# A change to a kernel

A Trainium2 kernel in raw Bass. Each change is traced through the code before it is run; then its result is given, and at the end why.

## The inputs

From the reference program:

~~~python
D_MODEL = 1024
BATCH = 1
SEQ = 1024
DEPTH = 1
DEC_BATCH = 8
DEC_SEQ = 16
PAST_LEN = 1024
CHUNK = 64
D_RNN = 1024
N_LRU_BLOCKS = 16
LRU_BLOCK = D_RNN // N_LRU_BLOCKS
CONV_W = 4
LRU_C = 8.0
SB_HEADS = 4
SB_HEAD_DIM = 128
SB_WIDTH = SB_HEADS * SB_HEAD_DIM
Q_BLOCK = 128
KEY_BLOCK = 128
ML_HEADS = 4
ML_QK_DIM = 64
ML_V_DIM = 128
ML_QK_WIDTH = ML_HEADS * ML_QK_DIM
ML_V_WIDTH = ML_HEADS * ML_V_DIM
N_BRANCH = 3
N_EXPERTS = 32
TOP_K = 4
D_FF = 512
SWIGLU_LIMIT = 7.0
SWIGLU_ALPHA = 1.702
MAX_GROUP_BLOCK = 1024
D_PLE = 256
DN_ALPHA = (2 * DEPTH) ** 0.25
DN_BETA = (8 * DEPTH) ** -0.25
LN_EPS = 1e-5
IN_WIDTHS = (D_RNN, D_RNN, SB_WIDTH, SB_WIDTH, SB_WIDTH, ML_QK_WIDTH, ML_QK_WIDTH,
             ML_V_WIDTH, ML_V_WIDTH, ML_HEADS, ML_HEADS, N_BRANCH * D_MODEL)
N_IN = sum(IN_WIDTHS)
F_GATE_OFF = sum(IN_WIDTHS[:10])
F32 = jnp.float32
kernel_name = 'hybrid_streaming_encoder_step'
~~~

The reference program's inputs, by name, type and shape:

~~~text
x_prompt: float32 [1, 1024, 1024]
x_sample: float32 [8, 16, 1024]
cache_sb_k: float32 [1, 8, 1024, 4, 128]
cache_sb_v: float32 [1, 8, 1024, 4, 128]
state_conv: float32 [1, 8, 3, 1024]
state_lru: float32 [1, 8, 1024]
state_mlstm_c: float32 [1, 8, 4, 64, 128]
state_mlstm_n: float32 [1, 8, 4, 64]
state_mlstm_m: float32 [1, 8, 4]
p_prompt: float32 [1, 1, 1024, 256]
p_sample: float32 [1, 8, 16, 256]
w_in: float32 [1, 1024, 8200]
b_in: float32 [1, 8200]
conv_w: float32 [1, 4, 1024]
conv_b: float32 [1, 1024]
lru_wr: float32 [1, 16, 64, 64]
lru_br: float32 [1, 1024]
lru_wi: float32 [1, 16, 64, 64]
lru_bi: float32 [1, 1024]
lru_lambda: float32 [1, 1024]
ml_norm_g: float32 [1, 512]
w_pa: float32 [1, 1024, 1024]
w_pb: float32 [1, 512, 1024]
w_pc: float32 [1, 512, 1024]
w_out: float32 [1, 1024, 1024]
ln1_g: float32 [1, 1024]
ln1_b: float32 [1, 1024]
router_w: float32 [1, 1024, 32]
router_b: float32 [1, 32]
exp_w1: float32 [1, 32, 1024, 1024]
exp_b1: float32 [1, 32, 1024]
exp_w2: float32 [1, 32, 512, 1024]
exp_b2: float32 [1, 32, 1024]
ple_w: float32 [1, 256, 1024]
ple_gate_w: float32 [1, 1024, 1024]
ple_gate_b: float32 [1, 1024]
ln2_g: float32 [1, 1024]
ln2_b: float32 [1, 1024]
~~~

## The kernel

This version passes the check below. Parts that the changes do not touch are left out, as marked.

~~~python
from contextlib import ExitStack, contextmanager
import numpy as np
import concourse.bass as bass
from concourse import mybir
F32 = mybir.dt.float32
I32 = mybir.dt.int32
U32 = mybir.dt.uint32
F32R = mybir.dt.float32r
ALU = mybir.AluOpType
ACT = mybir.ActivationFunctionType
AX_X = mybir.AxisListType.X
P = 128
D = 1024
DT = D // P
TP = 1024
NB, LS = 8, 16
TS = NB * LS
T = TP + TS
NT = T // P
# ... lines 20 to 28 left out
NE, TOPK, FF = 32, 4, 512
FT = FF // P
# ... lines 31 to 39 left out
SLOTS = 192
NSLOT = T * TOPK + NE * SLOTS
MAXBLK = NSLOT // SLOTS
# ... lines 43 to 48 left out
    def sem(name):
        owned.append(nc.alloc_semaphore(name))
        return owned[-1]
# ... lines 52 to 64 left out
        lo = ctx.enter_context(nc.sbuf_tensor("w_stream_low", [P, self.WR * 512], F32R, side="right"))
        self.raw, self.hi, self.lo = (t[:].rearrange("p (s n) -> p s n", n=512) for t in (raw, hi, lo))
        self.a_raw, self.a_hi, self.a_lo = (t[:, 0:3 * DT * P].rearrange("p (s k c) -> p s k c", s=3, k=DT)
                                            for t in (raw, hi, lo))
        sem = ctx.enter_context(stage_semaphores(nc))
# ... lines 70 to 118 left out
def stage_front(nc, g, x_hi, x_lo, stream):
    with ExitStack() as ctx:
        sem = ctx.enter_context(stage_semaphores(nc))
        x = ctx.enter_context(nc.sbuf_tensor("x_tokens", [P, NT, D], F32))
        rows = ctx.enter_context(nc.sbuf_tensor("vector_rows", [P, P], F32))
# ... lines 124 to 136 left out
        turned = sem("x_turned")
# ... lines 138 to 153 left out
        def part(t, n):
# ... lines 155 to 159 left out
        def _(sp):
            xp = g.x_prompt[0].rearrange("(i p) d -> i p d", p=P)
            for i in range(NT):
                sp.dma_start(x[:, i, :], xp[i] if i < NT - 1 else g.x_sample.rearrange("b t d -> (b t) d")
                             ).then_inc(x_in[i], 16)
                if i == 2:
                    for dst, src in loads:
                        sp.dma_start(dst, src).then_inc(rows_in, 16)
# ... lines 168 to 172 left out
        def _(pool):
            pool.memset(g.ident[:], 0.0).then_inc(filled, 1)
            pool.wait_ge(filled, 1)
            pool.affine_select(out=g.ident[:], in_=g.ident[:], compare_op=ALU.not_equal, fill=1.0,
                               base=0, pattern=[[-1, P]], channel_multiplier=1).then_inc(ident_ready, 1)
# ... lines 178 to 185 left out
            pool.affine_select(out=g.tri_neg[:], in_=g.tri_neg[:], compare_op=ALU.is_ge, fill=0.0,
                               base=0, pattern=[[-1, P]], channel_multiplier=1)
            pool.affine_select(out=g.tri_before[:], in_=g.tri_before[:], compare_op=ALU.is_ge, fill=0.0,
                               base=-1, pattern=[[1, P]], channel_multiplier=-1)
            pool.affine_select(out=g.strict[:], in_=g.strict[:], compare_op=ALU.is_ge, fill=0.0,
                               base=-1, pattern=[[1, P]], channel_multiplier=-1)
            pool.affine_select(out=g.strict_s[:], in_=g.strict_s[:], compare_op=ALU.is_ge, fill=0.0,
                               base=-1, pattern=[[1, P]], channel_multiplier=-1).then_inc(masks, 1)
            pool.affine_select(out=g.causal[:], in_=g.causal[:], compare_op=ALU.is_ge, fill=NEG,
                               base=0, pattern=[[1, P]], channel_multiplier=-1)
            pool.affine_select(out=g.causal_s[:], in_=g.causal_s[:], compare_op=ALU.is_ge, fill=NEG,
                               base=0, pattern=[[1, P]], channel_multiplier=-1).then_inc(masks, 1)
            pool.affine_select(out=g.sel[:], in_=g.sel[:], compare_op=ALU.not_equal, fill=1.0,
                               base=0, pattern=[[-1, H], [0, P]], channel_multiplier=1)
            pool.wait_ge(masks, 2)
            for tile, fill in ((g.strict_s, 0.0), (g.causal_s, NEG)):
                view = tile[:].rearrange("s (b t) -> s b t", t=LS)
                pool.affine_select(out=view, in_=view, compare_op=ALU.is_ge, fill=fill, base=0,
                                   pattern=[[-LS, NB], [0, LS]], channel_multiplier=1)
        @block.tensor
        def _(pe):
            pe.wait_ge(ident_ready, 1)
            for n, (i, q) in enumerate(units):
# ... lines 209 to 214 left out
                last.then_inc(turned, 1)
                if n == 9:
                    pe.wait_ge(rows_in, 16 * len(loads))
                    nc.tensor.transpose(g.bank[6][:, 0:P], rows[:], g.ident[:]).then_inc(row_turned, 1)
# ... lines 219 to 223 left out
        def _(act):
            for n in range(len(units)):
                act.wait_ge(turned, n + 1)
                nc.scalar.copy(part(x_hi, n), bank(n)).then_inc(high, 1)
# ... lines 228 to 260 left out
def stage_lru(nc, g, x_hi, x_lo, stream):
    order = [("x", 0)] + [piece for m in range(DT) for piece in (("x", m + 1), ("g", m)) if piece[1] < DT]
    at = {piece: n for n, piece in enumerate(order)}
    with ExitStack() as ctx:
        sem = ctx.enter_context(stage_semaphores(nc))
        def sb(name, shape, dt=F32):
            return ctx.enter_context(nc.sbuf_tensor(name, shape, dt))
# ... lines 268 to 406 left out
        def _(act):
# ... lines 408 to 420 left out
            def gate_tanh(m):
                for c, (lo, hi) in enumerate(CHUNKS3):
# ... lines 423 to 427 left out
                    for half in range(2):
                        rows, src = slice(64 * half, 64 * half + 64), slice(64 - 64 * half, 128 - 64 * half)
# ... lines 430 to 553 left out
def stage_ml_project(nc, g, x_hi, x_lo, turn, m, stream):
    NBK, R = 6, 3
# ... lines 556 to 558 left out
    with ExitStack() as ctx:
        sem = ctx.enter_context(stage_semaphores(nc))
        def sb(name, shape, dt=F32):
            return ctx.enter_context(nc.sbuf_tensor(name, shape, dt))
# ... lines 563 to 572 left out
        spare = k_tok[0:H].rearrange("h i d -> h (i d)")
# ... lines 574 to 601 left out
        turned = sem("g_turned")
# ... lines 603 to 683 left out
        def _(pe):
# ... lines 685 to 704 left out
            def turn_gates():
# ... lines 706 to 711 left out
                last.then_inc(turned, 1)
# ... lines 713 to 715 left out
                last.then_inc(turned, 1)
# ... lines 717 to 771 left out
        def _(dve):
# ... lines 773 to 825 left out
            dve.wait_ge(turned, 2)
# ... lines 827 to 847 left out
        def _(act):
            def gate_rows(q):
                act.wait_ge(gate_prod, q + 1)
                for c, (lo, hi) in enumerate(GATE_PARTS[q]):
                    for a, row in enumerate((ig, fg)):
                        part = 32 * a
# ... lines 854 to 905 left out
        sem = ctx.enter_context(stage_semaphores(nc))
        def sb(name, shape, dt=F32):
            return ctx.enter_context(nc.sbuf_tensor(name, shape, dt))
# ... lines 909 to 1039 left out
        sem = ctx.enter_context(stage_semaphores(nc))
# ... lines 1041 to 1043 left out
        p, half, par = self.units[u]
# ... lines 1045 to 1054 left out
def stage_sb_prompt(nc, g, qT, kT, v_tok, cache):
    units = [(h, qb) for h in range(H) for qb in (4, 3, 5, 2, 6, 1, 7, 0)]
    N, LAG, R, WR = len(units), 3, 4, 4
    groups = [(n, lo, min(lo + 4, qb + 1)) for n, (h, qb) in enumerate(units) for lo in range(0, qb + 1, 4)]
    group_of = [[i for i, (m, lo, hi) in enumerate(groups) if m == n] for n in range(N)]
    with ExitStack() as ctx:
        sem = ctx.enter_context(stage_semaphores(nc))
        def sb(name, shape):
            return ctx.enter_context(nc.sbuf_tensor(name, shape, F32))
# ... lines 1064 to 1145 left out
        def _(pool):
            for n, (h, qb) in enumerate(units):
                pool.wait_ge(sig_ready, n + 1)
                for tile, fill in ((stay, 1.0), (w, 0.0)):
                    part = tile[:, n % R, qb * P:(qb + 1) * P]
                    last = pool.affine_select(out=part, in_=part, compare_op=ALU.is_ge, fill=fill, base=-1,
                                              pattern=[[-1, P]], channel_multiplier=1)
                last.then_inc(masked, 1)
        @block.vector
        def _(dve):
            one = g.ones[:, 0:1]
            def scan(n):
                keys = (units[n][1] + 1) * P
                part = stay[:, n % R, 0:keys][:, ::-1]
# ... lines 1160 to 1174 left out
def stage_sb_sample(nc, g, qT, k_new, v_new, cache):
# ... lines 1176 to 1178 left out
    F, U, KR, VR = len(phases), len(units), cache.KR, cache.VR
    HW = HALF * P
    with ExitStack() as ctx:
        sem = ctx.enter_context(stage_semaphores(nc))
        def sb(name, shape):
            return ctx.enter_context(nc.sbuf_tensor(name, shape, F32))
# ... lines 1185 to 1233 left out
        def _(pool):
# ... lines 1235 to 1241 left out
            pool.affine_select(out=seg[:], in_=seg[:], compare_op=ALU.is_ge, fill=0.0, base=0,
                               pattern=[[-LS, NB]], channel_multiplier=1).then_inc(zeroed, 1)
            pool.wait_ge(zeroed, 3)
            pool.affine_select(out=seg[:], in_=seg[:], compare_op=ALU.is_ge, fill=0.0, base=LS - 1,
                               pattern=[[LS, NB]], channel_multiplier=-1).then_inc(seg_ready, 1)
            pool.memset(y_rows[:], 0.0).then_inc(zeroed, 1)
        @block.tensor
        def _(pe):
# ... lines 1250 to 1314 left out
            nc.tensor.transpose(g.bank[6][:, 0:P], g.strict_s[:], g.ident[:]).then_inc(mask_turned, 1)
# ... lines 1316 to 1386 left out
        def _(dve):
            one = g.ones[:, 0:1]
            def scan(f):
                p, half = phases[f]
                lo, hi = half * HW, (half + 1) * HW
                part = stay[:, p % 2, lo:hi][:, ::-1]
# ... lines 1393 to 1421 left out
            def new_left():
# ... lines 1423 to 1432 left out
                for p in range(G):
                    part = stay_new[:, p, ::-1]
# ... lines 1435 to 1462 left out
def stage_mlstm(nc, g, m, ycT, load_ahead):
    U, S_IN, E_M, G_W = range(4)
    A = HD + 1
    with ExitStack() as ctx:
        sem = ctx.enter_context(stage_semaphores(nc))
        def sb(name, shape):
            return ctx.enter_context(nc.sbuf_tensor(name, shape, F32))
# ... lines 1470 to 1558 left out
        def _(pool):
# ... lines 1560 to 1563 left out
            pool.affine_select(out=seg[:], in_=seg[:], compare_op=ALU.is_ge, fill=0.0, base=0,
                               pattern=[[-LS, NB]], channel_multiplier=1).then_inc(filled, 1)
            pool.wait_ge(filled, 3)
            pool.affine_select(out=seg[:], in_=seg[:], compare_op=ALU.is_ge, fill=0.0, base=LS - 1,
                               pattern=[[LS, NB]], channel_multiplier=-1).then_inc(filled, 1)
# ... lines 1569 to 1701 left out
        def _(dve):
# ... lines 1703 to 1767 left out
            for i in range(NT):
                for h in range(H):
                    part = hc[:, i, h * P:(h + 1) * P]
# ... lines 1771 to 1775 left out
        def sb(name, shape):
            return ctx.enter_context(nc.sbuf_tensor(name, shape, F32))
# ... lines 1778 to 1783 left out
        self.src = ((g.w_pa, DT, 0), (g.w_pb, H, 0), (g.w_pc, H, H))
# ... lines 1785 to 1793 left out
        for half in range(2):
# ... lines 1795 to 1811 left out
        half, k = divmod(n, DT)
        sp.dma_start(self.w[:, n % self.WR, :], self.source[:, k, half * 512:(half + 1) * 512]
                     ).then_inc(self.w_in[n % self.WR], 16)
def stage_mix(nc, g, mixT, yb, yc, early, out_early):
# ... lines 1816 to 1822 stand in the diff
            return ctx.enter_context(nc.sbuf_tensor(name, shape, dt))
        x_hi = sb("xT_chunk_high", [P, DT, CHUNK3], F32R)
# ... lines 1825 to 1832 left out
        sig = sb("gate_sigmoid", [P, RING, CHUNK3])
# ... lines 1834 to 1849 left out
        Y_PARTS = {0: (0, yb, 0), 1: (H, yc, 0), DT: (0, xa, 0), 2 * DT: (H, xa, H)}
# ... lines 1851 to 1870 left out
        def _(pe):
            for n, (c, r, m) in enumerate(units):
                if n >= NSET:
                    pe.wait_ge(mul_ready, n - NSET + 1)
# ... lines 1875 to 1895 left out
        def _(act):
# ... lines 1897 to 1903 left out
            def y_high_part(n):
                c = n // U
                to, src, first = Y_PARTS[n % U]
# ... lines 1907 to 1909 left out
                for k in range(H):
                    nc.scalar.copy(y_hi[:, to + k, :], src[:, first + k, cols]).then_inc(y_high, 1)
# ... lines 1912 to 1921 left out
            for n, (c, r, m) in enumerate(units):
# ... lines 1923 to 1930 left out
                if n >= RING:
                    act.wait_ge(mul_ready, n - RING + 1)
                    if adds(n - RING + 1):
                        act.wait_ge(add_ready, adds(n - RING + 1))
# ... lines 1935 to 1939 left out
        def _(dve):
# ... lines 1941 to 1945 left out
            def y_low_part(n):
                c = n // U
                to, src, first = Y_PARTS[n % U]
# ... lines 1949 to 1988 left out
def stage_out(nc, g, mixT, x1T, early, load_ahead):
    R, WR = 3, OutInputs.WR
    w, w_in = early.w, early.w_in
    pieces = [(half, k) for half in range(2) for k in range(DT)]
    with ExitStack() as ctx:
        sem = ctx.enter_context(stage_semaphores(nc))
        def sb(name, shape, dt=F32):
            return ctx.enter_context(nc.sbuf_tensor(name, shape, dt))
# ... lines 1997 to 2023 left out
        turned = sem("o_turned")
# ... lines 2025 to 2029 left out
        def _(sp):
# ... lines 2031 to 2034 left out
            for i in range(NT):
                if i >= R:
                    sp.wait_ge(x1_out[i % R], 16 * (i // R))
                    sp.wait_ge(turned, 2 * (i - R + 1))
                src = xp[i] if i < NT - 1 else g.x_sample.rearrange("b t d -> (b t) d")
                sp.dma_start(x[:, i % R, :], src).then_inc(x_in[i % R], 16)
                if i == 0:
                    for a, v in enumerate((g.ln1_g, g.ln1_b)):
                        sp.dma_start(norm[:, a, :], v.broadcast_to([P, D])).then_inc(norm_in, 16)
# ... lines 2044 to 2046 left out
        def _(pe):
            def turn(i):
# ... lines 2049 to 2052 left out
                for half in range(2):
# ... lines 2054 to 2059 left out
                    last.then_inc(turned, 1)
# ... lines 2061 to 2079 left out
        def _(dve):
# ... lines 2081 to 2094 left out
            for i in range(NT):
                s = i % R
                dve.wait_ge(x_in[s], 16 * (i // R + 1))
                for half in range(2):
                    n = 2 * i + half
                    part = x[:, s, half * 512:(half + 1) * 512]
# ... lines 2101 to 2122 left out
        def _(act):
            def move(i):
                for half in range(2):
                    n = 2 * i + half
                    act.wait_ge(turned, n + 1)
# ... lines 2128 to 2170 left out
        def sb(name, shape):
            return ctx.enter_context(nc.sbuf_tensor(name, shape, F32))
# ... lines 2173 to 2179 left out
        half, k = n // PIECES, n % PIECES
# ... lines 2181 to 2184 left out
        rows = self.g.p_prompt[0, 0, i * P:(i + 1) * P, :] if i < NT - 1 else self.g.p_sample[0].rearrange(
            "b t d -> (b t) d")
# ... lines 2187 to 2194 left out
def stage_route(nc, g, x1T, early):
    R = 3
    rw, rb, wr, p_tok, rw_in, w_in, p_in = (early.rw, early.rb, early.wr, early.p_tok, early.rw_in, early.w_in,
                                            early.p_in)
    with ExitStack() as ctx:
        sem = ctx.enter_context(stage_semaphores(nc))
        def sb(name, shape, dt=F32):
            return ctx.enter_context(nc.sbuf_tensor(name, shape, dt))
        cmp = sb("block_compare", [P, MAXBLK, NE])
# ... lines 2204 to 2218 left out
        before = sb("picked_before_tile", [P, NT + 1, NE])
        blocks = sb("blocks", [P, 4, NE])
        gsum = sb("gate_sum", [P, NT, 1])
        dest_f = sb("dest_f", [P, NT * TOPK])
        bid = sb("block_ids", [P, MAXBLK])
        ctl_f = sb("control_f", [P, 1 + MAXBLK])
        code = sb("pick_tokens_gates", [P, NT, TOPK, 2], I32)
        dest = sb("pick_slots", [P, NT * TOPK], I32)
        fill = sb("unused_slots", [P, NSLOT // 64, 2], I32)
# ... lines 2228 to 2231 left out
        bg = sb("ple_gate_bias", [P, D])
        pT_hi = sb("pT_high", [P, 2, T], F32R)
        pT_lo = sb("pT_low", [P, 2, T], F32R)
# ... lines 2235 to 2240 stand in the diff
        x_high = sem("t_x_high")
        x_split = sem("t_x_split")
# ... lines 2243 to 2269 left out
        scattered = sem("t_scattered")
# ... lines 2271 to 2281 left out
        def _(sp):
# ... lines 2283 to 2286 left out
                sp.dma_start(x1[:, n % R, :], g.x1_d[i * P:(i + 1) * P, half * 512:(half + 1) * 512]
                             ).then_inc(x1_in[n % R], 16)
# ... lines 2289 to 2294 stand in the diff
            sp.dma_start(g.table_d.rearrange("(p c) o -> p (c o)", p=64), fill[0:64].rearrange("p c o -> p (c o)")
                         ).then_inc(fill_out, 16)
# ... lines 2297 to 2299 left out
            for i in range(3, NT):
                sp.wait_ge(p_turned, (i - 3) // 2 + 1)
# ... lines 2302 to 2307 stand in the diff
            pool.wait_ge(b2_clear, 1)
            pool.memset(b2_p[:].bitcast(F32), 0.0).then_inc(b2_clear, 1)
# ... lines 2310 to 2312 left out
            pool.memset(fill[:, :, 1], 0).then_inc(ids_ready, 1)
            pool.iota(code[:, :, :, 0], pattern=[[P, NT], [0, TOPK]], base=0, channel_multiplier=1)
# ... lines 2315 to 2320 stand in the diff
            pool.wait_ge(gates_kept, 1)
            pool.wait_ge(w_split, 2 * PIECES)
            for i in range(NT):
                for k in range(TOPK):
                    c = i * TOPK + k
                    pool.indirect_dma_start(
                        out=g.table_d, out_offset=bass.IndirectOffsetOnAxis(ap=dest[:, c:c + 1], axis=0),
                        in_=code[:, i, k, :], in_offset=None).then_inc(scattered, 16)
            pool.wait_ge(scattered, 16 * NT * TOPK)
        @block.tensor
        def _(pe):
# ... lines 2332 to 2354 left out
            for i in range(NT):
# ... lines 2356 to 2358 left out
                for k in range(2):
                    last = nc.tensor.transpose(g.bank[6 + i // 2 % 2][:, (k * 2 + i % 2) * P:(k * 2 + i % 2 + 1) * P],
                                               p_tok[:, i % 3, k * P:(k + 1) * P], g.ident[:])
                if i % 2 or i == NT - 1:
                    last.then_inc(p_turned, 1)
                if i == 3:
                    pe.wait_ge(logit_moved, 3)
                    for j in range(NT):
# ... lines 2367 to 2372 stand in the diff
                    pe.wait_ge(mul_ready, n - 1)
                gate, proj = g.bank[2 + 2 * (n % 2)], g.bank[3 + 2 * (n % 2)]
                for k in range(PIECES):
# ... lines 2376 to 2379 left out
                    else:
                        if k == DT and half == 0:
                            pe.wait_ge(p_moved, i // 2 + 1)
                        hi, lo = (part[:, k - DT, i * P:(i + 1) * P] for part in (pT_hi, pT_lo))
# ... lines 2384 to 2388 left out
                        last.then_inc(w_free, 1)
# ... lines 2390 to 2395 stand in the diff
                                     start=True, stop=True).then_inc(rank_prod, 1)
                    turn_gates()
# ... lines 2398 to 2403 stand in the diff
                i, half = units[n]
# ... lines 2405 to 2443 left out
            for n, (i, half) in enumerate(units):
# ... lines 2445 to 2454 left out
                if n == 0:
                    for half in range(2):
# ... lines 2457 to 2459 left out
                        act.dma_start(g.residual_d[T + P:T + SLOTS, cols],
                                      pT_hi[0:SLOTS - P, half, 0:512].bitcast(F32)).then_inc(pad_out, 16)
# ... lines 2462 to 2465 left out
        def _(dve):
# ... lines 2467 to 2487 left out
            def add_residual(n):
# ... lines 2489 to 2498 left out
                part = x1[:, n % R, :]
# ... lines 2500 to 2541 left out
            nblk, upto, base, one = (blocks[:, a, :] for a in range(4))
            def count_blocks():
# ... lines 2544 to 2557 left out
                link(nc.vector.tensor_tensor(base, upto, nblk, ALU.subtract))
                link(nc.vector.tensor_scalar(base, base, float(SLOTS), None, ALU.mult))
            def place():
                link(nc.vector.tensor_tensor(rank[:], rank[:], base.unsqueeze(1).broadcast_to([P, NT, NE]), ALU.add))
                for k in range(TOPK):
# ... lines 2563 to 2566 left out
            def set_control():
                link(nc.vector.tensor_tensor(cmp[:], upto.unsqueeze(1).broadcast_to([P, MAXBLK, NE]),
                                             bid[:].unsqueeze(2).broadcast_to([P, MAXBLK, NE]), ALU.is_le))
                link(nc.vector.tensor_reduce(ctl_f[:, 1:], cmp[:], AX_X, ALU.add))
                link(nc.vector.tensor_scalar(ctl_f[:, 1:], ctl_f[:, 1:], float(NE - 1), None, ALU.min))
                link(nc.vector.tensor_scalar(bid[:, 0::2], bid[:, 0::2], upto[:, NE - 1:NE], None, ALU.is_lt))
# ... lines 2573 to 2578 stand in the diff
            rows_low(1)
            for c in range(5):
                n = min(2, NT - 2 * c)
                part = slice(2 * c * P, (2 * c + n) * P)
                dve.wait_ge(p_high, c + 1)
# ... lines 2584 to 2589 stand in the diff
                if n + 2 < len(units):
                    rows_low(n + 2)
# ... lines 2592 to 2596 left out
                    count_blocks()
                if n == 4:
# ... lines 2599 to 2604 stand in the diff
    HF = FF // 2
    GLU_LIMIT = float(np.float32(7.0 / (1.0 + np.exp(-1.702 * 7.0))))
    OUTS = ((6, 1, 0), (7, 1, 1), (4, 0, 0), (5, 0, 1))
    with ExitStack() as ctx:
        sem = ctx.enter_context(stage_semaphores(nc))
        def sb(name, shape, dt=F32):
            return ctx.enter_context(nc.sbuf_tensor(name, shape, dt))
        w1 = sb("expert_w1", [P, 2, DT, 2, HF])
        w2 = sb("expert_w2", [P, FT, D])
        w1_lo = sb("expert_w1_low", [P, 2, DT, 2, HF], F32R)
# ... lines 2615 to 2627 stand in the diff
        xgT = sb("slot_rowsT", [P, 2, DT, 2, SLOTS], F32R)
        hid = sb("gate_and_up", [P, 2, 2, SLOTS])
        low = sb("low_part_and_bias", [P, 2, 2, SLOTS])
        act_t = sb("expert_act", [P, 2, SLOTS])
        act_p = sb("expert_act_parts", [P, FT, 2 * SLOTS], F32R)
# ... lines 2633 to 2656 stand in the diff
        t_high = sem("e_t_high")
        t_moved = sem("e_t_moved")
# ... lines 2659 to 2687 left out
        def expert_of(eng, n):
            return eng.value_load(g.ctl[0:1, bass.ds(n + 1, 1)], min_val=0, max_val=NE - 1)
# ... lines 2690 to 2692 left out
        def _(sp):
            def load_w1(e, pair):
                src = g.exp_w1[0][bass.ds(e, 1)].rearrange("o (k p) n -> p (o k) n", p=P)
                for part in range(2):
                    lo = part * FF + pair * HF
                    sp.dma_start(w1[:, pair, :, part, :], src[:, :, lo:lo + HF]).then_inc(w1_in[pair], 16)
# ... lines 2699 to 2711 stand in the diff
            e = expert_of(sp, 1)
            sp.wait_ge(w1_split, 2)
            load_w1(e, 0)
            sp.wait_ge(w1_all_split, 1)
            load_w1(e, 1)
            def step(n, par, ahead):
# ... lines 2718 to 2721 left out
                if ahead == 2:
                    e2 = expert_of(sp, n + 2)
                    sp.wait_ge(w1_split, 3 * n + 5)
                    load_w1(e2, 0)
                    sp.wait_ge(w1_all_split, n + 2)
                    load_w1(e2, 1)
            each_block(sp, step)
        @block.gpsimd
        def _(pool):
            def wait(semaphore, value):
                pool.wait_ge(semaphore, value)
                pool.nop().then_inc(waits_passed, 1)
            def gather(n):
                pool.tensor_copy(idx[:], table[:, bass.ds(n, 1), 0:2].rearrange("p o r -> p (o r)")
                                 ).then_inc(idx_ready, 1)
                wait(idx_ready, n + 1)
                for r, (lo, rows) in enumerate(ROWS):
                    pool.indirect_dma_start(
                        out=xg[0:rows, r, :], out_offset=None, in_=g.x1_d,
                        in_offset=bass.IndirectOffsetOnAxis(ap=idx[0:rows, r:r + 1], axis=0)
                    ).then_inc(xg_in, 16)
            def keep_codes(n):
                pool.tensor_copy(out_idx[:], table[:, bass.ds(n, 1), 2:4].rearrange("p o r -> p (o r)")
                                 ).then_inc(codes_kept, 1)
                wait(codes_kept, n + 1)
            def w1_last_low_part(m):
                wait(w1_high, 4 * m + FT)
                pool.tensor_tensor(w1_chunk(w1_lo, FT - 1), w1_chunk(w1, FT - 1),
                                   w1_chunk(w1_hi, FT - 1).bitcast(F32), ALU.subtract).then_inc(w1_last_split, 1)
# ... lines 2751 to 2768 stand in the diff
            def step(n, par, ahead):
                if ahead:
                    wait(t_ready, 4 * n + 8)
                    if ahead == 2:
                        gather(n + 2)
                    w1_last_low_part(n + 1)
                keep_codes(n)
                wait(y_free, 4 * n + 8)
                for r, (lo, rows) in enumerate(ROWS):
                    pool.indirect_dma_start(
                        out=g.residual_d, out_offset=bass.IndirectOffsetOnAxis(ap=out_idx[0:rows, r:r + 1], axis=0),
                        in_=y[0:rows, r, :], in_offset=None, compute_op=ALU.add).then_inc(y_out, 16)
                wait(y_out, 32 * n + 32)
# ... lines 2782 to 2784 left out
        def _(pe):
            def turn_rows(m, q):
                pe.wait_ge(xg_in, 32 * m + 32)
                pe.wait_ge(t_moved, 4 * m + q + 1)
                for k in range(2):
                    for r, (lo, rows) in enumerate(ROWS):
                        f = 2 * q + k
                        last = nc.tensor.transpose(
                            g.bank[q % 2][:, (2 * k + r) * P:(2 * k + r + 1) * P],
                            xg[:, r, f * P:(f + 1) * P], g.ident[:])
# ... lines 2795 to 2812 stand in the diff
                n4 = 4 * n
                for f in range(FT):
                    if f < FT - 1:
# ... lines 2816 to 2821 left out
                    for part in range(2):
                        out = g.bank[2 + f % 2 * 2 + part]
                        for k in range(DT):
                            if f == 0 and part == 0 and k % 2 == 0:
                                pe.wait_ge(t_moved, n4 + k // 2 + 3)
                            hi, lo = (w1_chunk(tile, f)[:, k, part, :] for tile in (w1_hi, w1_lo))
                            nc.tensor.matmul(out[:, 0:2 * SLOTS], hi, xgT[:, par, k].rearrange("p a s -> p (a s)"),
# ... lines 2829 to 2834 left out
                for f in range(FT):
                    pe.wait_ge(w2_split, n4 + f + 1)
                    pe.wait_ge(act_split, n4 + f + 1)
                    for bank, r, half in OUTS:
                        lo, rows = ROWS[r]
# ... lines 2840 to 2842 left out
                        if r:
                            both = act_r1[:, f, :]
                            nc.tensor.matmul(out, both, w2_hi[:, f, cols], start=(f == 0), stop=False)
                            last = nc.tensor.matmul(out, both, w2_lo[:, f, cols], start=False, stop=(f == FT - 1))
                        else:
# ... lines 2848 to 2850 left out
                            last = nc.tensor.matmul(out, a_lo, w2_hi[:, f, cols], start=False, stop=(f == FT - 1))
                        if f == FT - 1:
                            last.then_inc(y_ready, 1)
            each_block(pe, step)
# ... lines 2855 to 2861 stand in the diff
                nc.scalar.copy(xgT[:, par, 2 * q:2 * q + 2, 0, :],
                               g.bank[q % 2][:].rearrange("p (k s) -> p k s", k=2)[:, :, 0:SLOTS]).then_inc(t_high, 1)
            for f in range(FT):
# ... lines 2865 to 2868 left out
            def step(n, par, ahead):
                n4 = 4 * n
                for f in range(FT):
                    act.wait_ge(h_ready, n4 + f + 1)
                    act.wait_ge(b1_picked, n + 1)
                    for part in range(2):
                        last = nc.scalar.activation(low[:, f % 2, part, :],
                                                    g.bank[2 + 2 * (f % 2) + part][:, SLOTS:2 * SLOTS],
                                                    ACT.Identity, bias=b1[:, par, part * FT + f:part * FT + f + 1])
# ... lines 2878 to 2892 left out
                for u, (bank, r, half) in enumerate(OUTS):
                    act.wait_ge(y_ready, n4 + u + 1)
                    cols = slice(half * 512, (half + 1) * 512)
                    if r:
                        nc.scalar.activation(y[0:S1, 1, cols], g.bank[bank][S1:2 * S1, :], ACT.Copy,
                                             scale=gate[S1:2 * S1, par, 1:2]).then_inc(y_low, 1)
# ... lines 2899 to 2901 left out
                if ahead:
                    w1_high_part(FT - 1, n + 1)
            each_block(act, step)
        @block.vector
        def _(dve):
            def w1_low_part(f, m4):
                dve.wait_ge(w1_high, m4 + f + 1)
                nc.vector.tensor_tensor(w1_chunk(w1_lo, f), w1_chunk(w1, f), w1_chunk(w1_hi, f).bitcast(F32),
                                        ALU.subtract).then_inc(w1_split, 1)
            def rows_low_part(par, m, q):
                dve.wait_ge(t_high, 4 * m + q + 1)
# ... lines 2913 to 2943 stand in the diff
                    for q in range(4):
                        rows_low_part(0, 0, q)
            def step(n, par, ahead):
                n4 = 4 * n
                e = expert_of(dve, n)
                nc.vector.tensor_copy(b1[:, par, :], b1T[:, bass.ds(e, 1), :].rearrange("p o f -> p (o f)")
                                      ).then_inc(b1_picked, 1)
                nc.vector.tensor_copy(gate[:, par, :], gate_table[:, bass.ds(n, 1), :].rearrange("p o r -> p (o r)")
# ... lines 2952 to 2954 left out
                for f in range(FT):
# ... lines 2956 to 2981 left out
                for u, (bank, r, half) in enumerate(OUTS[0:2]):
                    part = y[0:S1, r, half * 512:(half + 1) * 512]
                    dve.wait_ge(y_low, 2 * n + u + 1)
                    nc.vector.scalar_tensor_tensor(out=part, in0=g.bank[bank][0:S1, :], scalar=gate[0:S1, par, 1:2],
                                                   in1=part, op0=ALU.mult, op1=ALU.add).then_inc(y_free, 1)
# ... lines 2987 to 2989 left out
def stage_combine(nc, g):
    with ExitStack() as ctx:
        sem = ctx.enter_context(stage_semaphores(nc))
        def sb(name, shape):
            return ctx.enter_context(nc.sbuf_tensor(name, shape, F32))
# ... lines 2995 to 3012 left out
        def _(sp):
            for i in range(NT):
                sp.dma_start(res[:, i, :], g.residual_d[i * P:(i + 1) * P, :]).then_inc(res_in[i], 16)
                if i == 0:
                    for a, v in enumerate((g.ln2_g, g.ln2_b)):
                        sp.dma_start(norm[:, a, :], v.broadcast_to([P, D])).then_inc(norm_in, 16)
# ... lines 3019 to 3062 left out
def build_program(nc, i, o):
# ... lines 3064 to 3072 left out
    g.x1_d = nc.dram_tensor("x1_scratch", (T + 1, D), F32).ap()
    g.residual_d = nc.dram_tensor("residual_scratch", (T + SLOTS, D), F32).ap()
# ... lines 3075 to 3080 left out
    g.table_d = nc.dram_tensor("slot_table_scratch", (NSLOT, 2), I32).ap()
    with ExitStack() as ctx:
        def sb(name, shape, dt=F32):
            return ctx.enter_context(nc.sbuf_tensor(name, shape, dt))
        g.pair = bank_pairs(nc, ctx)
        g.bank = [g.pair[i // 2][:, i % 2, :] for i in range(8)]
# ... lines 3087 to 3092 stand in the diff
            g.ones, g.neg_ones, g.tri_neg, g.tri_before = (
# ... lines 3094 to 3168 left out
~~~

## The check

Each version is built for the chip and then run in the instruction-level simulator with its race detector on. The run must end, and the outputs must be finite and agree with the reference within bounds. A version can fail by a data race, a semaphore race, a deadlock, NaN or inf, wrong values, a read of memory that it has not written, or a refusal by the build. The simulator fills memory that was never written with NaN and refuses most reads of bytes that still belong to an earlier tile.

## Change 1, to the kernel above

~~~diff
--- before.py
+++ after.py
@@ -1816,7 +1816,7 @@
     ORDER = [(r, m) for r in (1, 2, 0) for m in range(DT)]
     C, U = len(CHUNKS3), len(ORDER)
     units = [(c, r, m) for c in range(C) for r, m in ORDER]
-    NSET, RING = 4, 4
+    NSET, RING = 4, 3
     with ExitStack() as ctx:
         sem = ctx.enter_context(stage_semaphores(nc))
         def sb(name, shape, dt=F32):
@@ -2235,6 +2235,22 @@
         x1 = sb("x1_rows", [P, R, 512])
         t = sb("ple_work", [P, 3, 512])
         lgT = t[0:NE].rearrange("p a n -> p (a n)")[:, 0:T]
+        b1_rows = cmp[:, NT * TOPK:NT * TOPK + 2 * P // NE, :].rearrange("p (a b) e -> p a (b e)", a=2)
+        place_of = sb("slot_place", [P, 2])
+        unused = sb("slot_unused", [P, MAXBLK])
+        spare = cmp[0:MAXBLK].rearrange("p b e -> p (b e)")
+        table_rows = spare[:, 0:2 * SLOTS]
+        table_f = spare[:, 2 * SLOTS:4 * SLOTS].rearrange("b (a s) -> b a s", a=2)
+        SLOT_ROWS = ((0, P), (P, SLOTS - P))
+        b1_in = sem("t_b1_in")
+        b1_turned = sem("t_b1_turned")
+        b1_moved = sem("t_b1_moved")
+        table_clear = sem("t_table_clear")
+        table_in = sem("t_table_in")
+        table_cast = sem("t_table_cast")
+        table_turned = sem("t_table_turned")
+        tokens_moved = sem("t_tokens_moved")
+        unused_ready = sem("t_unused_ready")
         w_high = sem("t_w_high")
         w_split = sem("t_w_split")
         w_free = sem("t_w_free")
@@ -2289,6 +2305,9 @@
             for a in range(3):
                 sp.dma_start(b2_raw[a * NE:(a + 1) * NE, :], g.exp_b2[0]).then_inc(b2_in, 16)
             sp.dma_start(bg[:], g.ple_gate_b.broadcast_to([P, D])).then_inc(bg_in, 16)
+            for half in range(2):
+                sp.dma_start(b1_rows[:, half, :], g.exp_b1[0].rearrange("e (f p) -> (e f) p", p=P)
+                             [half * P:(half + 1) * P, :]).then_inc(b1_in, 16)
             for n in range(R):
                 load_rows(n)
             sp.wait_ge(ids_ready, 1)
@@ -2302,6 +2321,9 @@
                 early.load_p(sp, i)
             for n in range(R, len(units)):
                 load_rows(n)
+            sp.wait_ge(scattered, 16 * NT * TOPK)
+            sp.dma_start(table_rows.bitcast(I32), g.table_d.rearrange("(b s) o -> b (s o)", s=SLOTS)
+                         ).then_inc(table_in, 16)
         @block.gpsimd
         def _(pool):
             pool.memset(gate_T[:].bitcast(F32), 0.0).then_inc(b2_clear, 1)
@@ -2315,6 +2337,12 @@
             pool.iota(eid[:], pattern=[[1, NE]], base=0, channel_multiplier=0, allow_small_or_imprecise_dtypes=True)
             pool.iota(bid[:], pattern=[[1, MAXBLK]], base=0, channel_multiplier=0,
                       allow_small_or_imprecise_dtypes=True).then_inc(ids_ready, 1)
+            pool.iota(place_of[:], pattern=[[P, 2]], base=0, channel_multiplier=1,
+                      allow_small_or_imprecise_dtypes=True).then_inc(table_clear, 1)
+            pool.wait_ge(table_clear, 1)
+            pool.memset(g.gate_table[:], 0.0).then_inc(table_clear, 1)
+            pool.wait_ge(table_clear, 2)
+            pool.memset(g.table[:], T).then_inc(table_clear, 1)
             pool.wait_ge(fill_out, 16)
             pool.wait_ge(ids_ready, 2)
             pool.wait_ge(dest_ready, 1)
@@ -2367,6 +2395,10 @@
                         last = nc.tensor.transpose(g.bank[0][:, j * NE:(j + 1) * NE], lgT[:, j * P:(j + 1) * P],
                                                    g.ident[0:NE, 0:NE])
                     last.then_inc(logit_prod, 1)
+                    pe.wait_ge(b1_in, 32)
+                    for j in range(2):
+                        last = nc.tensor.transpose(g.bank[1][:, j * P:(j + 1) * P], b1_rows[:, j, :], g.ident[:])
+                    last.then_inc(b1_turned, 1)
             for n, (i, half) in enumerate(units):
                 pe.wait_ge(x_split, n + 1)
                 if n >= 2:
@@ -2390,6 +2422,7 @@
                 last.then_inc(prod, 1)
                 if n == 1:
                     pe.wait_ge(picked_ready, 1)
+                    pe.wait_ge(b1_moved, 2)
                     nc.tensor.matmul(g.bank[0][:, 0:NT * NE], g.tri_before[:], picked[:].rearrange("p i e -> p (i e)"),
                                      start=True, stop=True).then_inc(rank_prod, 1)
                     nc.tensor.matmul(g.bank[1][:, 0:NT * NE], g.ones[:], picked[:].rearrange("p i e -> p (i e)"),
@@ -2398,6 +2431,11 @@
                     bias_rows(0)
                 if n:
                     bias_rows(n)
+            pe.wait_ge(table_cast, 1)
+            for a in range(2):
+                for r, (lo, rows) in enumerate(SLOT_ROWS):
+                    nc.tensor.transpose(g.bank[a][0:rows, r * 64:r * 64 + MAXBLK], table_f[:, a, lo:lo + rows],
+                                        g.ident[0:MAXBLK, 0:MAXBLK]).then_inc(table_turned, 1)
         @block.scalar
         def _(act):
             def rows_high(n):
@@ -2573,6 +2611,32 @@
                 link(nc.vector.tensor_reduce(ctl_f[:, 0:1], bid[:, 0::2], AX_X, ALU.add))
                 link(nc.vector.tensor_scalar(ctl_f[:, 0:1], ctl_f[:, 0:1], 1.0, None, ALU.subtract))
                 link(nc.vector.tensor_copy(g.ctl[:], ctl_f[:]))
+            def move_b1():
+                dve.wait_ge(b1_turned, 1)
+                turned = g.bank[1][:, 0:2 * P].rearrange("p (e f) -> p e f", e=NE)
+                nc.vector.tensor_copy(g.b1T[:, :, 0:FT], turned[:, :, 0:FT]).then_inc(b1_moved, 1)
+                nc.vector.tensor_scalar(g.b1T[:, :, FT:], turned[:, :, FT:], 1.0, None, ALU.add).then_inc(b1_moved, 1)
+            def cast_table():
+                dve.wait_ge(table_in, 16)
+                words = table_rows.rearrange("b (s a) -> b a s", a=2)
+                nc.vector.tensor_copy(table_f[:, 0, :], words[:, 0, :].bitcast(I32))
+                nc.vector.tensor_copy(table_f[:, 1, :], words[:, 1, :]).then_inc(table_cast, 1)
+            def keep_table():
+                dve.wait_ge(table_clear, 3)
+                dve.wait_ge(table_turned, 4)
+                for r, (lo, rows) in enumerate(SLOT_ROWS):
+                    tokens = g.bank[0][0:rows, r * 64:r * 64 + MAXBLK]
+                    nc.vector.tensor_copy(g.table[0:rows, :, r], tokens).then_inc(tokens_moved, 1)
+                    nc.vector.tensor_scalar(unused[0:rows, :], tokens, T - 0.5, None, ALU.is_gt).then_inc(unused_ready, 1)
+                    dve.wait_ge(unused_ready, r + 1)
+                    dve.wait_ge(tokens_moved, 2 * r + 1)
+                    nc.vector.scalar_tensor_tensor(out=g.table[0:rows, :, 2 + r], in0=unused[0:rows, :],
+                                                   scalar=place_of[0:rows, r:r + 1], in1=tokens, op0=ALU.mult,
+                                                   op1=ALU.add).then_inc(tokens_moved, 1)
+                    dve.wait_ge(tokens_moved, 2 * r + 2)
+                nc.vector.tensor_copy(g.gate_table[:, :, 0], g.bank[1][:, 0:MAXBLK])
+                for lo in (0, SLOTS - P):
+                    nc.vector.tensor_copy(g.gate_table[lo:lo + SLOTS - P, :, 1], g.bank[1][0:SLOTS - P, 64:64 + MAXBLK])
             rows_low(0)
             for n in range(PIECES):
                 weight_low(n)
@@ -2584,6 +2648,7 @@
                 nc.vector.tensor_tensor(pT_lo[:, :, part],
                                         g.bank[6 + c % 2][:].rearrange("p (k t) -> p k t", k=2)[:, :, 0:n * P],
                                         pT_hi[:, :, part].bitcast(F32), ALU.subtract).then_inc(p_moved, 1)
+            move_b1()
             pick()
             for n in range(len(units)):
                 add_bias(n)
@@ -2599,6 +2664,9 @@
                     place()
                 if n == 5:
                     set_control()
+                if n == 2 * NT - 2:
+                    cast_table()
+            keep_table()
 def stage_experts(nc, g):
     S0, S1 = P, SLOTS - P
     ROWS = ((0, S0), (S0, S1))
@@ -2615,13 +2683,9 @@
         w2_lo = sb("expert_w2_low", [P, FT, D], F32R)
         w1_hi = sb("expert_w1_high", [P, 2, DT, 2, HF], F32R)
         w2_hi = sb("expert_w2_high", [P, FT, D], F32R)
-        b1T = sb("expert_b1T", [P, NE, DT])
+        b1T, table, gate_table = g.b1T, g.table, g.gate_table
         b1 = sb("expert_b1", [P, 2, DT])
-        table = sb("slot_table", [P, MAXBLK, 4], I32)
-        gate_table = sb("slot_gate_table", [P, MAXBLK, 2])
         gate = sb("slot_gates", [P, 2, 2])
-        place = sb("slot_place", [P, 2])
-        unused = sb("slot_unused", [P, MAXBLK])
         out_idx = sb("slot_rows_out", [P, 2], I32)
         idx = sb("slot_tokens", [P, 2], I32)
         xg = sb("slot_rows", [P, 2, D])
@@ -2633,24 +2697,13 @@
         act_hi, act_r1 = act_p[:, :, 0:SLOTS], act_p[:, :, S0:S0 + 2 * S1]
         act_lo = (act_p[:, :, SLOTS + S1:], act_p[:, :, SLOTS:SLOTS + S1])
         y = sb("expert_y", [P, 2, D])
-        b1_rows = y[:, 0, 0:2 * P].rearrange("p (a c) -> p a c", a=2)
-        table_rows = y[0:MAXBLK, 1, 0:2 * SLOTS]
-        table_f = y[0:MAXBLK, 1, 2 * SLOTS:4 * SLOTS].rearrange("b (a s) -> b a s", a=2)
-        b1_in = sem("e_b1_in")
-        table_in = sem("e_table_in")
-        table_cast = sem("e_table_cast")
-        table_turned = sem("e_table_turned")
-        table_ready = sem("e_table_ready")
         rows_cleared = sem("e_rows_cleared")
-        place_ready = sem("e_place_ready")
-        unused_ready = sem("e_unused_ready")
         gate_picked = sem("e_gate_picked")
         idx_ready = sem("e_idx_ready")
         codes_kept = sem("e_codes_kept")
-        b1_turned = sem("e_b1_turned")
-        b1_moved = sem("e_b1_moved")
         b1_picked = sem("e_b1_picked")
         xg_in, y_out = (sem(f"e_{n}") for n in ("xg_in", "y_out"))
+        w1_first_in = sem("e_w1_first_in")
         w1_in = [sem(f"e_w1_in{pair}") for pair in range(2)]
         w2_in = sem("e_w2_in")
         t_ready = sem("e_t_ready")
@@ -2699,13 +2752,12 @@
             def load_w2(e):
                 sp.dma_start(w2[:], g.exp_w2[0][bass.ds(e, 1)].rearrange("o (k p) n -> p (o k) n", p=P)
                              ).then_inc(w2_in, 16)
-            sp.dma_start(table_rows.bitcast(I32), g.table_d.rearrange("(b s) o -> b (s o)", s=SLOTS)
-                         ).then_inc(table_in, 16)
-            for half in range(2):
-                sp.dma_start(b1_rows[:, half, :], g.exp_b1[0].rearrange("e (f p) -> (e f) p", p=P)
-                             [half * P:(half + 1) * P, :]).then_inc(b1_in, 16)
             e = expert_of(sp, 0)
-            load_w1(e, 0)
+            src = g.exp_w1[0][bass.ds(e, 1)].rearrange("o (k p) n -> p (o k) n", p=P)
+            for f, landed in enumerate((w1_first_in, w1_in[0])):
+                for part in range(2):
+                    lo = part * FF + f * P
+                    sp.dma_start(w1[:, 0, :, part, f * P:(f + 1) * P], src[:, :, lo:lo + P]).then_inc(landed, 16)
             sp.wait_ge(xg_in, 32)
             load_w1(e, 1)
             load_w2(e)
@@ -2751,18 +2803,9 @@
                 wait(w1_last_split, m + 1)
                 wait(w1_split, 3 * m + 3)
                 pool.nop().then_inc(w1_all_split, 1)
-            pool.iota(place[:], pattern=[[P, 2]], base=0, channel_multiplier=1,
-                      allow_small_or_imprecise_dtypes=True).then_inc(place_ready, 1)
-            wait(place_ready, 1)
-            pool.memset(gate_table[:], 0.0).then_inc(place_ready, 1)
-            wait(place_ready, 2)
-            pool.memset(table[:], T).then_inc(rows_cleared, 1)
-            wait(rows_cleared, 1)
+            gather(0)
             pool.memset(xg[S1:P, 1, :], 0.0).then_inc(rows_cleared, 1)
-            wait(rows_cleared, 2)
             pool.nop().then_inc(y_left, 1)
-            pool.wait_ge(table_ready, 7)
-            gather(0)
             pool.wait_ge(t_ready, 4)
             gather(1)
             w1_last_low_part(0)
@@ -2795,18 +2838,7 @@
                 last.then_inc(t_ready, 1)
             for s, credits in ((t_moved, 2), (h_free, 2), (y_free, 4)):
                 nc.tensor.nop().then_inc(s, credits)
-            pe.wait_ge(b1_in, 32)
-            for half in range(2):
-                last = nc.tensor.transpose(g.bank[2][:, half * P:(half + 1) * P], b1_rows[:, half, :], g.ident[:])
-            last.then_inc(b1_turned, 1)
-            pe.wait_ge(table_cast, 1)
-            for a in range(2):
-                for r, (lo, rows) in enumerate(ROWS):
-                    nc.tensor.transpose(g.bank[3 + 2 * a + r][0:rows, 0:MAXBLK], table_f[:, a, lo:lo + rows],
-                                        g.ident[0:MAXBLK, 0:MAXBLK]).then_inc(table_turned, 1)
-            pe.wait_ge(b1_moved, 2)
-            pe.wait_ge(table_ready, 7)
-            pe.wait_ge(rows_cleared, 2)
+            pe.wait_ge(rows_cleared, 1)
             for q in range(4):
                 turn_rows(0, q)
             def step(n, par, ahead):
@@ -2855,7 +2887,10 @@
         @block.scalar
         def _(act):
             def w1_high_part(f, m):
-                act.wait_ge(w1_in[f // 2], 32 * m + 32)
+                if f == 0 and isinstance(m, int):
+                    act.wait_ge(w1_first_in, 32)
+                else:
+                    act.wait_ge(w1_in[f // 2], 32 * m + 32)
                 nc.scalar.copy(w1_chunk(w1_hi, f), w1_chunk(w1, f)).then_inc(w1_high, 1)
             def rows_high_part(par, m, q):
                 act.wait_ge(t_ready, 4 * m + q + 1)
@@ -2913,31 +2948,6 @@
                 hi, lo = (xgT[:, par, 2 * q:2 * q + 2, a, :] for a in range(2))
                 nc.vector.tensor_tensor(lo, g.bank[q % 2][:].rearrange("p (k s) -> p k s", k=2)[:, :, 0:SLOTS],
                                         hi.bitcast(F32), ALU.subtract).then_inc(t_moved, 1)
-            dve.wait_ge(table_in, 16)
-            words = table_rows.rearrange("b (s a) -> b a s", a=2)
-            nc.vector.tensor_copy(table_f[:, 0, :], words[:, 0, :].bitcast(I32))
-            nc.vector.tensor_copy(table_f[:, 1, :], words[:, 1, :]).then_inc(table_cast, 1)
-            dve.wait_ge(rows_cleared, 1)
-            for r, (lo, rows) in enumerate(ROWS):
-                tokens = g.bank[3 + r][0:rows, 0:MAXBLK]
-                dve.wait_ge(table_turned, r + 1)
-                nc.vector.tensor_copy(table[0:rows, :, r], tokens).then_inc(table_ready, 1)
-                nc.vector.tensor_scalar(unused[0:rows, :], tokens, T - 0.5, None, ALU.is_gt).then_inc(unused_ready, 1)
-                dve.wait_ge(unused_ready, r + 1)
-                nc.vector.scalar_tensor_tensor(out=table[0:rows, :, 2 + r], in0=unused[0:rows, :],
-                                               scalar=place[0:rows, r:r + 1], in1=tokens, op0=ALU.mult, op1=ALU.add
-                                               ).then_inc(table_ready, 1)
-                dve.wait_ge(table_ready, 2 * r + 2)
-            dve.wait_ge(table_turned, 4)
-            nc.vector.tensor_copy(gate_table[:, :, 0], g.bank[5][:, 0:MAXBLK]).then_inc(table_ready, 1)
-            for lo in (0, S1):
-                nc.vector.tensor_copy(gate_table[lo:lo + S1, :, 1], g.bank[6][0:S1, 0:MAXBLK]).then_inc(table_ready, 1)
-            dve.wait_ge(table_ready, 7)
-            dve.wait_ge(b1_turned, 1)
-            turned = g.bank[2][:, 0:2 * P].rearrange("p (e f) -> p e f", e=NE)
-            nc.vector.tensor_copy(b1T[:, :, 0:FT], turned[:, :, 0:FT]).then_inc(b1_moved, 1)
-            nc.vector.tensor_scalar(b1T[:, :, FT:], turned[:, :, FT:], 1.0, None, ALU.add).then_inc(b1_moved, 1)
-            dve.wait_ge(b1_moved, 2)
             for f in range(FT - 1):
                 w1_low_part(f, 0)
                 if f == 0:
@@ -3087,6 +3097,9 @@
         g.ident, g.eps = sb("ident", [P, P]), sb("ln_eps", [P, 1])
         g.gates = sb("expert_gates", [P, NT * TOPK])
         g.ctl = sb("loop_control", [P, 1 + MAXBLK], I32)
+        g.table = sb("slot_table", [P, MAXBLK, 4], I32)
+        g.gate_table = sb("slot_gate_table", [P, MAXBLK, 2])
+        g.b1T = sb("expert_b1T", [P, NE, D // P])
         with ExitStack() as trunk:
             def tb(name, shape):
                 return trunk.enter_context(nc.sbuf_tensor(name, shape, F32))
~~~

### Trace

1. Hunks in order.
- stage_mix: RING 4 to 3; `sig` shrinks to [P, 3, CHUNK3].
- stage_route declarations: `b1_rows`, `table_rows`, `table_f` as views of `cmp`; new `place_of`, `unused`; nine semaphores.
- Route SP: two b1 loads (`b1_in`); after `scattered`, the table load (`table_in`).
- Route Pool: iota of `place_of`, memsets of `g.gate_table`, `g.table` (`table_clear`).
- Route PE: b1 transposes into bank 1; wait `b1_moved`; four table transposes into banks 0 and 1.
- Route DVE: `move_b1`, `cast_table` at n == 16, `keep_table` last.
- stage_experts: table and b1 preparation removed from SP, Pool, PE, DVE; first w1 load split over `w1_first_in` and `w1_in[0]`; `gather(0)` moved ahead of the `xg` memset; PE waits `rows_cleared` 1; ACT wait altered.
- build_program: `g.table`, `g.gate_table`, `g.b1T` become global.

2. Constants. T = 1152, NT = 9, NSLOT = 4608 + 6144 = 10752, MAXBLK = 56. `cmp` holds 56 × 32 = 1792 floats per partition. `b1_rows` covers blocks 36..43, floats 1152..1407, all 128 partitions. `table_rows` is floats 0..383, `table_f` floats 384..767, partitions 0..55. The three views are disjoint and in bounds.

3. RING = 3. The printed waits use RING symbolically: `act.wait_ge(mul_ready, n - RING + 1)` at n = 3 needs unit 0 multiplied, which depends on no later ACT work. PE needs `mul_ready >= n - 3` from n = 4. No cycle appears. The readers of `sig` and the function `adds` are left out.

4. `w1_in[0]` counts. Old `load_w1(e, 0)` gave 2 × 16 = 32. New: f = 0 sends two DMAs to `w1_first_in` (32), f = 1 two to `w1_in[0]` (32). With HF = 256, columns f·128..(f+1)·128 of each part fill the same region as before. ACT f = 0, m = 0 waits `w1_first_in >= 32`; f = 1 waits `w1_in[0] >= 32`, its own DMAs. Later blocks add 32 each, so `32 * m + 32` still fits. Is f = 0 ever called with a Python int m above 0? Then the wait would pass at once. The only printed call in `step` is `w1_high_part(FT - 1, n + 1)`; n feeds `bass.ds(n + 1, 1)`, which points to a register index. The other calls and `each_block` are left out.

5. Bank 1 for the b1 transposes at i == 3. The wait `pe.wait_ge(logit_moved, 3)` precedes the bank 0 writes of the passing code and now the bank 1 writes too; the count of 3 matches three logit chunks, but their banks are in lines left out. `move_b1` reads bank 1 after `b1_turned >= 1`, and the rank matmul at n == 1 overwrites bank 1 only after `pe.wait_ge(b1_moved, 2)`. `pick()` then reads bank 0, same engine. Deadlock? `b1_turned` comes at i == 3 of the p loop and adds only the wait for `b1_in`, issued early by SP.

6. `b1_rows` inside `cmp`. `set_control` at n == 5 writes all of `cmp` on DVE, which follows `dve.wait_ge(b1_turned, 1)`, posted by the last transpose; the Trainium skill, "TensorE: Matmul & The Clock Gate", states that matmuls finish in program order, so both reads are done. Scratch use of `cmp` by `pick` or `place` is left out; the offset of 36 blocks equals NT·TOPK and both run after `move_b1`.

7. Table load against `set_control`. SP writes `cmp[0:56, 0:384]` after `sp.wait_ge(scattered, 576)`. The scatters wait on `dest_ready`, `gates_kept`, `w_split`; `place()` is at n == 4, before `set_control` at n == 5, which writes and reads `cmp`. Is the DMA ordered after n == 5? The SP queue first runs `load_rows(n)` for n up to 17, into slot n % 3. The wait inside `load_rows` is left out; the slot ring of R = 3 requires unit 14's residual work to be released before load 17, and DVE work for unit 14 follows the linked chain of `set_control` in program order. The chain is closed if that wait is on a DVE or later semaphore.

8. `cast_table` at n == 16 waits `table_in >= 16`. SP reaches the table DMA after `load_rows(17)`, needing units up to 14, and `scattered`, needing Pool's scatters. Pool's new waits on `table_clear` are self-fed. `gates_kept` and `w_split` come before n = 16, since weights are split in the first half at the latest by use. No cycle shows. DVE reads `table_rows`, writes `table_f`, both disjoint.

9. Table transposes after the unit loop. Bank 0 columns 0..55 and 64..119, bank 1 likewise; 128 or 64 output partitions, fp32, within a bank. Who else touches banks 0 and 1 late? Perhaps `turn_gates()` at n == 1 and `bias_rows(n)` for every n up to 17, with `add_residual(n)` on DVE. Gate and projection use banks 2..5 (`2 + 2 * (n % 2)`, `3 + 2 * (n % 2)`), so `bias_rows` writes either banks 0/1 or banks 6/7. Banks 0 and 1 carry the rank products from n == 1 until `count_blocks` at n == 3, while `turn_gates()`, `bias_rows(0)` and `bias_rows(1)` are issued straight after those matmuls. Writing banks 0/1 there would overwrite the rank result in the passing version, which favours banks 6/7, free after the p loop. If it did use banks 0/1, `add_residual(17)` would follow `cast_table` and collide. The bodies are left out. Earlier DVE reads of banks 0/1 precede `table_cast`.

10. `keep_table`. `table_clear >= 3` orders the memsets and iota; `table_turned >= 4` covers all four transposes. r = 0: copy gives `tokens_moved` 1, `unused_ready` 1, waits 1 and 1, scalar_tensor_tensor gives 2, wait 2. r = 1: 3, wait 3, then 4, wait 4; `unused` is rewritten only after the wait for 2. One PSUM tensor input per instruction; SBUF inputs both start at partition 0. The last copies write partitions 0..63 and 64..127 from bank 1 rows 0..63, the shift the old code made from bank 6. They carry no increment and rely on the block end.

11. Removed waits in stage_experts. `table_ready`, `b1_moved`, `place_ready` are replaced by the stage boundary. The dropped `wait(rows_cleared, 2)` on Pool: `gather(0)` writes `xg[0:128, 0]` and `xg[0:64, 1]`; the memset writes `xg[64:128, 1]`, disjoint. PE waits `rows_cleared >= 1`, now the single increment, and `xg_in >= 32`. `idx` is read after `wait(idx_ready, 1)`. Banks 2..6 have no early users left, and `y` no longer hosts the views. `waits_passed` loses four increments; no printed line waits on it.

12. Space. The globals add 896 + 448 + 1024 = 2368 bytes per partition in every stage; RING = 3 returns one CHUNK3 row in stage_mix. No total can be formed. Semaphores: route gains nine, experts loses eight net.

13. No printed line shows a fault. The riskiest new accesses are the table transposes into banks 0/1, closed by `pe.wait_ge(table_cast, 1)` provided `bias_rows` uses other banks, and the table DMA over `cmp`, closed through the `load_rows` ring. A race there ranks first among remaining risks, an SBUF refusal second. The forecast is a pass.

Verdict before the run: it passes the check (chance of passing: 62 in 100).

### Result

The version passed the check. It also gave the right result on a Trainium2 chip.

## Why change 1 passed

A near version failed with a data race:

~~~text
RaceCondition: Single-core race (core 0)
WRITE(slot_unused) without proper synchronization with prior op READ(slot_unused) which is DVE instruction #1336, but this WRITE is only synchronized with DVE instructions through #1335.
[cut]
~~~

From that version to this one:

~~~diff
--- before.py
+++ after.py
@@ -2630,8 +2630,9 @@
                     nc.vector.tensor_scalar(unused[0:rows, :], tokens, T - 0.5, None, ALU.is_gt).then_inc(unused_ready, 1)
                     dve.wait_ge(unused_ready, r + 1)
-                    dve.wait_ge(tokens_moved, r + 1)
+                    dve.wait_ge(tokens_moved, 2 * r + 1)
                     nc.vector.scalar_tensor_tensor(out=g.table[0:rows, :, 2 + r], in0=unused[0:rows, :],
                                                    scalar=place_of[0:rows, r:r + 1], in1=tokens, op0=ALU.mult,
-                                                   op1=ALU.add)
+                                                   op1=ALU.add).then_inc(tokens_moved, 1)
+                    dve.wait_ge(tokens_moved, 2 * r + 2)
                 nc.vector.tensor_copy(g.gate_table[:, :, 0], g.bank[1][:, 0:MAXBLK])
                 for lo in (0, SLOTS - P):
~~~

The spot where the near version raced is `keep_table`, where one buffer, `unused`, serves both trips of `r`. Trip 0 reads it in `scalar_tensor_tensor(... in0=unused[0:rows, :] ...)`, and trip 1 rewrites partitions 0..63 of it with `tensor_scalar(unused[0:rows, :], tokens, T - 0.5, ...)`.

Two pieces order them: `.then_inc(tokens_moved, 1)` on the reader and `dve.wait_ge(tokens_moved, 2 * r + 2)` after it. `tokens_moved` reaches 1 and 2 on trip 0, 3 and 4 on trip 1, which is why the earlier wait is `2 * r + 1`.

The near version had neither piece. Its message reports a WRITE of `slot_unused` against a prior READ, DVE #1336, synchronized only through #1335. The pair is trip 1's `tensor_scalar` and trip 0's `scalar_tensor_tensor`, since no other write of `unused` follows a read of it; #1335 is then likely the trip 0 write that `unused_ready` covers.

The rule comes from the message: program order on DVE does not by itself order a write after an earlier read. The Trainium skill, "VectorE: DVE Perf Modes", measures only a same-engine read after write as unsafe; no chip run of the near version is shown. The removed code in stage_experts held the same pair, protected by `dve.wait_ge(table_ready, 2 * r + 2)`.

The trace in hindsight. The forecast was right. Step 10 decided it: "`unused` is rewritten only after the wait for 2", although step 13 ranked other accesses as riskier. Step 12 is false at "in every stage": in stage_experts the three globals replace local tensors of the same sizes, so they add nothing there. Steps 3, 4, 5, 6, 7, 8 and 9 rested on left-out lines; step 9 guessed banks 6/7 for `bias_rows`. The pass settles, for the checker, the bank 0/1 reuse, the table DMA over `cmp`, RING = 3 and SBUF space.

To carry over. When a VectorE loop that reuses one scratch buffer is moved and its semaphore renamed, check that the last reader of each trip is still covered by a wait or an explicit drain before the next trip's write, and recount the other waits on that semaphore.
